# A change to a kernel

A Trainium2 kernel in Tile. Each change is traced through the code before it is run; then its result is given, and at the end why.

## The inputs

From the reference program:

~~~python
D_MODEL = 2048
BATCH = 1
SEQ = 512
DEPTH = 2
EPS = 1e-6
GRID_W = 64
HEAD_DIM = 128
ATTN_HEADS = D_MODEL // 256
KV_HEADS = max(1, ATTN_HEADS // 4)
ATTN_WIDTH = ATTN_HEADS * HEAD_DIM
KV_WIDTH = KV_HEADS * HEAD_DIM
Q_BLOCK = 128
ROPE_THETA = 10000.0
ROPE_HALF = HEAD_DIM // 2
LRU_WIDTH = D_MODEL // 2
LRU_BLOCKS = 8
LRU_BLOCK = LRU_WIDTH // LRU_BLOCKS
LRU_C = 8.0
CONV_W = 4
CONV_PAD = (2, 1)
EVEN_IN = ATTN_WIDTH + 2 * KV_WIDTH + ATTN_WIDTH + 2 * LRU_WIDTH
EVEN_MIX = ATTN_WIDTH + LRU_WIDTH
MLSTM_HEADS = 8
MLSTM_V_DIM = D_MODEL // MLSTM_HEADS
MLSTM_QK_DIM = MLSTM_V_DIM // 2
MLSTM_WIDTH = MLSTM_HEADS * MLSTM_V_DIM
MLSTM_QK_WIDTH = MLSTM_HEADS * MLSTM_QK_DIM
MLSTM_CHUNK = 128
N_GATE_SETS = 4
ODD_IN = 2 * MLSTM_QK_WIDTH + 3 * MLSTM_WIDTH + N_GATE_SETS * MLSTM_HEADS
N_EVEN = (DEPTH + 1) // 2
N_ODD = DEPTH // 2
kernel_name = 'hybrid_gqa_rglru_mlstm_encoder'
~~~

The reference program's inputs, by name, type and shape:

~~~text
x: float32 [1, 512, 2048]
norm_gain: float32 [2, 2048]
final_gain: float32 [2048]
even_w_in: float32 [1, 2048, 4608]
even_w_out: float32 [1, 2048, 2048]
q_norm_gain: float32 [1, 128]
k_norm_gain: float32 [1, 128]
conv_w: float32 [1, 4, 1024]
conv_b: float32 [1, 1024]
lru_wa: float32 [1, 2, 8, 128, 128]
lru_ba: float32 [1, 2, 1024]
lru_wx: float32 [1, 2, 8, 128, 128]
lru_bx: float32 [1, 2, 1024]
lru_lambda: float32 [1, 2, 1024]
odd_w_in: float32 [1, 2048, 8224]
odd_gate_bias: float32 [1, 4, 8]
odd_norm_gain: float32 [1, 2048]
odd_w_out: float32 [1, 2048, 2048]
~~~

## The kernel

This version passes the check below. Parts that the changes do not touch are left out, as marked.

~~~python
from collections import deque
from contextlib import ExitStack
import numpy as np
import concourse.bacc as bacc
import concourse.bass as bass
import concourse.tile as tile
from concourse import mybir
from concourse.bass_utils import run_bass_kernel_spmd
F32 = mybir.dt.float32
F32R = mybir.dt.float32r
I32 = mybir.dt.int32
AF = mybir.ActivationFunctionType
ALU = mybir.AluOpType
AX = mybir.AxisListType
P = 128
S = 512
D = 2048
NT = S // P
KT = D // P
NCH = KT // 2
EPS = 1e-6
SCALE = 128 ** -0.5
NEG = -1e30
SLOT = 1032
NSLOT = 37
PB_BA, PB_BX, PB_LAM, PB_CW, PB_CB = 0, 16, 32, 48, 80
PB_G1, PB_G2, PB_GN = 88, 104, 120
PB_GF = 136
PB_COLS = 152
class Builder:
    def __init__(self, ctx, tc, a):
# ... lines 32 to 34 left out
        self.cp = ent(tc.tile_pool(name="const", bufs=1))
        self.wp = ent(tc.tile_pool(name="wts", bufs=3))
        self.wq = ent(tc.tile_pool(name="wops", bufs=4))
        self.sp = ent(tc.tile_pool(name="slots", bufs=NSLOT))
        self.hp = ent(tc.tile_pool(name="halves", bufs=8))
        self.mp = ent(tc.tile_pool(name="small", bufs=4))
        self.bank = ent(tc.tile_pool(name="bulk", bufs=4, space=mem.PSUM))
        self.aux = ent(tc.tile_pool(name="aux", bufs=4, space=mem.PSUM))
        self.dp = ent(tc.tile_pool(name="dram", bufs=1, space=mem.DRAM))
        self.lanes = [deque(), deque()]
        self.uid = 0
    def name(self, s):
        self.uid += 1
        return f"{s}{self.uid}"
    def slot(self, s, dt=F32):
        return self.sp.tile([P, SLOT], dt, tag="slot", name=self.name(s))
    def slot2(self, s, dt=F32):
        return self.slot(s, dt)[:, 0:1024].rearrange("p (a b) -> p a b", a=2)
    def half(self, s, dt=F32):
        return self.hp.tile([P, 512], dt, tag="half", name=self.name(s))
    def psum(self, s, dt=F32):
        return self.aux.tile([P, 512], dt, tag="aux", name=self.name(s))
    def small(self, n, s, bufs=4):
        return self.mp.tile([P, n], F32, tag=f"sm_{s}", name=self.name(s), bufs=bufs)
    def const(self, shape, s, dt=F32):
        return self.cp.tile(shape, dt, tag=s, name=s)
    def add(self, lane, gen):
        self.lanes[lane].append(gen)
    def pump(self, lane, n=1):
        q = self.lanes[lane]
        while n > 0 and q:
            try:
                next(q[0])
                n -= 1
            except StopIteration:
                q.popleft()
    def drain_until(self, lane, cond):
        while not cond():
            assert self.lanes[lane], "nothing left to wait for"
            self.pump(lane)
    def rsqrt(self, dst, src, n):
        v = self.nc.vector
        b, c = self.small(n, f"rsb{n}", 2), self.small(n, f"rsc{n}", 2)
        v.tensor_scalar(out=b.bitcast(I32), in0=src.bitcast(I32), scalar1=1, scalar2=None,
                        op0=ALU.arith_shift_right)
        v.tensor_scalar(out=b.bitcast(I32), in0=b.bitcast(I32), scalar1=-1.0,
                        scalar2=float(0x5F3759DF), op0=ALU.mult, op1=ALU.add)
        for it in range(3):
            v.tensor_mul(c, b, b)
            v.scalar_tensor_tensor(out=c, in0=c, scalar=-0.5, in1=src, op0=ALU.mult, op1=ALU.mult)
            o = dst if it == 2 else b
            v.scalar_tensor_tensor(out=o, in0=c, scalar=1.5, in1=b, op0=ALU.add, op1=ALU.mult)
    def mean_rsqrt(self, dst, ssq, width, n):
        ms = self.small(n, f"ms{n}", 2)
        self.nc.vector.tensor_scalar(out=ms, in0=ssq, scalar1=1.0 / width, scalar2=EPS,
                                     op0=ALU.mult, op1=ALU.add)
        self.rsqrt(dst, ms, n)
        return ms
    def log1p_exp_neg_abs(self, x, n):
# ... lines 94 to 107 left out
        return q
    def split(self, h, l, x):
        self.nc.scalar.copy(h, x)
        self.nc.vector.tensor_sub(l, x, h.bitcast(F32))
    def mm(self, out, a, b, start, stop):
        self.nc.tensor.matmul(out, a, b, start=start, stop=stop)
    def tr(self, out, x, ident):
        self.nc.tensor.transpose(out, x, ident)
    def tr_split(self, oh, ol, xh, xl, view=None):
        for src, dst, eng in ((xh, oh, self.nc.scalar.copy), (xl, ol, self.nc.vector.tensor_copy)):
            ps = self.psum("tr", F32R)
            for i in range(4):
                c = slice(i * P, (i + 1) * P)
                self.tr(ps[:, c], src[:, c], self.identr)
            ps = ps.bitcast(F32)
            eng(dst, ps if view is None else view(ps))
    def mm3(self, out, ah, al, bh, bl, start=True, stop=True):
        self.mm(out, ah, bh, start=start, stop=False)
        self.mm(out, ah, bl, start=False, stop=False)
        self.mm(out, al, bh, start=False, stop=stop)
    def load_consts(self):
        nc, a = self.nc, self.a
        self.ident = self.const([P, P], "ident")
        self.identr = self.const([P, P], "identr", F32R)
        self.pb = self.const([P, PB_COLS], "pb")
        nc.scalar.dma_start(out=self.pb, in_=a["params"])
        nc.scalar.dma_start(out=self.ident, in_=a["ident"])
        nc.vector.tensor_copy(self.identr, self.ident)
        self.ones = self.const([P, P], "ones")
        nc.gpsimd.memset(self.ones, 1.0)
        self.rcol = self.const([P, NT], "rcol")
        self.rB = self.const([P, S], "rB")
        self.r2 = self.const([P, NT], "r2")
        self.r2s = self.const([P, NT], "r2s")
        self.ms2 = self.const([P, NT], "ms2")
        self.lamc = self.const([P, 16], "lamc")
        self.lamn = self.const([P, 16], "lamn")
        self.masks = self.const([P, 2, P], "masks")
        nc.scalar.dma_start(out=self.masks, in_=a["masks"].rearrange("m p f -> p m f"))
        self.gbias = self.const([P, 32], "gbias")
        nc.scalar.dma_start(out=self.gbias, in_=a["gate_bias"].partition_broadcast(P))
    def w_chunk(self, g, c):
        ap = g["w"]
        return ap[2 * c * P:(2 * c + 2) * P, :].rearrange("(j p) f -> p j f", p=P)
    def emit_load(self, i):
# ... lines 153 to 157 left out
        raw = self.wp.tile([P, 2, 512], F32, tag="raw", name=self.name("raw"))
        if g["lay"] == "W7":
# ... lines 160 to 165 left out
            return
        self.nc.sync.dma_start(out=raw, in_=self.w_chunk(g, c))
        self.raw[i] = raw
    def emit_split(self, i):
        if i >= len(self.steps):
            return
        g, c = self.steps[i]
        if g.get("pre"):
            g["pre"](c)
        raw = self.raw.pop(i)
        if g["lay"] == "W7":
            self.wsp[i] = self.w7_ops(*raw)
            return
        if g.get("resident") and c < 5:
            wh, wl = self.slot2("rwh", F32R), self.slot2("rwl", F32R)
        else:
            wh = self.wq.tile([P, 2, 512], F32R, tag="wh", name=self.name("wh"))
            wl = self.wq.tile([P, 2, 512], F32R, tag="wl", name=self.name("wl"))
        self.split(wh, wl, raw)
        self.wsp[i] = (wh, wl)
    def bulk_mm(self, g, ps, xs, ws, b, c):
        (xh, xl), (wh, wl) = xs, ws
        f = slice(b * P, (b + 1) * P)
        for j in range(2):
            st = c == 0 and j == 0
            sp = c == NCH - 1 and j == 1
            if g["lay"] == "T":
                self.mm3(ps, wh[:, j, f], wl[:, j, f], xh[:, j, :], xl[:, j, :], st, sp)
            else:
                self.mm3(ps, xh[:, j, f], xl[:, j, f], wh[:, j, :], wl[:, j, :], st, sp)
    def ahead(self, i, loads, splits):
        while self.nload <= i + loads:
            self.emit_load(self.nload)
            self.nload += 1
        while self.nsplit <= i + splits:
            self.emit_split(self.nsplit)
            self.nsplit += 1
    def run_steps(self, groups):
        self.steps = [(g, c) for g in groups for c in range(NCH)]
        self.raw, self.wsp = {}, {}
        self.nload = self.nsplit = 0
        self.ahead(0, 2, 1)
        i = 0
        for g in groups:
            if g["lay"] == "W7":
                self.run_w7(g, i)
                i += NCH
                continue
            g["ps"] = [None] * 4
            if g.get("resident"):
                self.run_last(g, i)
                i += NCH
                continue
            for c in range(NCH):
                self.ahead(i, 3, 2)
                ws = self.wsp.pop(i)
                for b in range(4):
                    if c == 0:
                        g["ps"][b] = self.bank.tile([P, 512], F32, tag="bulk", name=self.name("bk"))
                    self.bulk_mm(g, g["ps"][b], g["x"](c), ws, b, c)
                    if c < NCH - 1 and b == 1:
                        self.pump(0)
                if c == NCH - 1:
                    for b in range(4):
                        g["evac"](b, g["ps"][b])
                    if g.get("after"):
                        g["after"]()
                    self.pump(0)
                self.pump(1)
                i += 1
    W7 = ((0, "B", 0, 0, 0), (5, "T", 1, 0, 1), (2, "B", 1, 1, 0), (6, "T", 2, 1, 1),
          (7, "B", 3, 2, 1), (4, "T", 0, 2, 0), (3, "T", 3, 3, 0))
    def w7_sums(self, raw):
        po = self.nc.gpsimd
        s = self.slot("w7s")[:, 0:1024].rearrange("p (c q f) -> p c q f", c=2, q=4)
        r = raw.rearrange("p (c j) (h f) -> p c j h f", c=2, h=2)
        a11, a21, a12, a22 = (r[:, :, j, h, :] for j in range(2) for h in range(2))
        for q, x, y, op in ((0, a21, a22, ALU.add), (2, a11, a21, ALU.subtract),
                            (1, s[:, :, 0, :], a11, ALU.subtract), (3, a12, s[:, :, 1, :], ALU.subtract)):
            po.tensor_tensor(out=s[:, :, q, :], in0=x, in1=y, op=op)
        return s
    def w7_ops(self, raw, s):
        wh = self.wq.tile([P, 8, P], F32R, tag="wh", name=self.name("wh"))
        wl = self.wq.tile([P, 8, P], F32R, tag="wl", name=self.name("wl"))
        self.split(wh[:, 0:4, :], wl[:, 0:4, :], raw.rearrange("p j (h f) -> p (j h) f", h=2))
        self.split(wh[:, 4:8, :], wl[:, 4:8, :], s)
        return wh, wl
    def x7_ops(self, raw, first):
        po = self.nc.gpsimd
        x = raw.rearrange("p j (t s) -> p t j s", t=2)
        bh, bl, th, tl, ts = (self.slot(n, dt)[:, 0:1024].rearrange("p (q s) -> p q s", q=4) for n, dt in
                              (("bh", F32R), ("bl", F32R), ("th", F32R), ("tl", F32R), ("ts", F32)))
        po.tensor_tensor(out=ts[:, 0, :], in0=x[:, 1, 0, :], in1=x[:, 0, 0, :], op=ALU.subtract)
        po.tensor_tensor(out=ts[:, 2, :], in0=x[:, 1, 1, :], in1=x[:, 1, 0, :], op=ALU.subtract)
        po.tensor_tensor(out=ts[:, 1, :], in0=x[:, 1, 1, :], in1=ts[:, 0, :], op=ALU.subtract)
        po.tensor_tensor(out=ts[:, 3, :], in0=x[:, 0, 1, :], in1=ts[:, 1, :], op=ALU.subtract)
        b4 = [b.rearrange("p (t j) s -> p t j s", t=2) for b in (bh, bl)]
        if first:
            po.memset(bh[:, 2, :].bitcast(F32), 0.0)
            self.split(b4[0][:, 0], b4[1][:, 0], x[:, 0])
            self.split(bh[:, 3, :], bl[:, 3, :], x[:, 1, 1, :])
        else:
            self.split(b4[0], b4[1], x)
        self.split(th, tl, ts)
        return {"B": (bh, bl), "T": (th, tl)}
    def run_w7(self, g, i):
        pool, tag = (self.bank, "bulk") if g["f"] % 2 == 0 else (self.aux, "aux")
        ps = [None] * 4
        def product(n, c):
            a, kind, q, b, hf = self.W7[n]
            wh, wl = self.wsp[i + c]
            xh, xl = g["x"](c)[kind]
            out = ps[b][:, hf * 256:hf * 256 + 256]
            last = c == NCH - 1 and (b == 3 or n % 2 == 1)
            if c == 0 and b < 3 and n % 2 == 0:
                z = (xh[:, 0:4:2, :], xh[:, 1:3, :], xh[:, 2:4, :])[b]
                self.mm(ps[b].rearrange("p (h s) -> p h s", h=2), wh[:, a, :], z, start=True, stop=False)
            else:
                self.mm(out, wh[:, a, :], xh[:, q, :], start=c == 0 and b == 3, stop=False)
            self.mm(out, wh[:, a, :], xl[:, q, :], start=False, stop=False)
            self.mm(out, wl[:, a, :], xh[:, q, :], start=False, stop=last)
        for c in range(NCH):
            self.ahead(i + c, 4, 3)
            if c == 0:
                ps = [pool.tile([P, 512], F32, tag=tag, name=self.name("s7")) for _ in range(4)]
            for n in range(7):
                product(n, c)
                if c == NCH - 1 and (n % 2 or n == 6):
                    self.w7_evac(g, n // 2, ps[n // 2])
            self.wsp.pop(i + c)
            self.pump(0)
            self.pump(1)
        if g.get("after"):
            g["after"]()
    def w7_evac(self, g, b, ps):
        v, po = self.nc.vector, self.nc.gpsimd
        x = self.xres[g["f"]].rearrange("p f (t s) -> p (f t) s", t=2)
        p2 = ps.rearrange("p (h s) -> p h s", h=2)
        if b == 0:
# ... lines 305 to 313 left out
        elif b == 2:
            v.tensor_add(x[:, 1:4:2, :], x[:, 1:4:2, :], p2[:, 0:1, :].to_broadcast([P, 2, 256]))
            v.tensor_add(x[:, 1, :], x[:, 1, :], p2[:, 1, :])
        else:
            v.tensor_add(x[:, 2, :], x[:, 2, :], p2[:, 0, :])
            g["evac"]()
class Layer1(Builder):
    def x_load(self, src):
        def f(c):
            t = self.slot2("xr")
            self.nc.sync.dma_start(
                out=t, in_=src[2 * c * P:(2 * c + 2) * P, :].rearrange("(j p) s -> p j s", p=P))
            self.xraw[c] = t
        return f
    def x_split(self, c, lst, goff):
        nc = self.nc
        raw = self.xraw.pop(c)
        h, l = self.slot2("xh", F32R), self.slot2("xl", F32R)
        for j in range(2):
            k = 2 * c + j
            gcol = self.pb[:, goff + k:goff + k + 1]
            nc.scalar.activation(h[:, j, :], raw[:, j, :], AF.Copy, scale=gcol)
            nc.vector.scalar_tensor_tensor(out=l[:, j, :], in0=raw[:, j, :], scalar=gcol,
                                           in1=h[:, j, :].bitcast(F32), op0=ALU.mult, op1=ALU.subtract)
        lst.append((h, l))
        for j in range(2):
            self.square_acc(raw[:, j, :], raw[:, j, :], c == 0 and j == 0)
    def square_acc(self, sq, x, first):
        self.nc.scalar.activation(sq, x, AF.Square)
        if first:
            self.acc = self.half("acc")
            self.nc.gpsimd.tensor_copy(self.acc, sq)
        else:
            self.nc.gpsimd.tensor_tensor(out=self.acc, in0=self.acc, in1=sq, op=ALU.add)
    def row_rsqrt(self, dst, tiles):
        n = len(tiles)
        pc = self.psum("stc")
        for i, tt in enumerate(tiles):
            self.mm(pc[:, 2 * i:2 * i + 2], self.acc[:, tt * P:(tt + 1) * P], self.ones[:, 0:2],
                    start=True, stop=True)
        s = self.small(n, "rowss", 2)
        self.nc.vector.tensor_copy(s, pc[:, 0:2 * n:2])
        return self.mean_rsqrt(dst, s, D, n)
    def stats_gen(self):
        nc = self.nc
        self.row_rsqrt(self.rcol, range(NT))
        scr = self.dp.tile([NT, P], F32, tag="rscr", name="rscr")
        nc.sync.dma_start(out=scr.rearrange("t p -> p t"), in_=self.rcol)
        nc.sync.dma_start(out=self.rB.rearrange("p (t q) -> p t q", t=NT), in_=scr.partition_broadcast(P))
        yield
        self.rope_tables()
        yield
    def stats2_gen(self):
        v = self.nc.vector
        ms = self.row_rsqrt(self.r2, range(NT))
        v.tensor_mul(self.ms2, ms, self.r2)
        v.tensor_scalar(out=self.r2s, in0=self.r2, scalar1=SCALE, scalar2=None, op0=ALU.mult)
        yield
    def lam_prep(self):
        nc = self.nc
        lam = self.pb[:, PB_LAM:PB_LAM + 16]
        lp = self.log1p_exp_neg_abs(lam, 16)
        m = self.small(16, "lam_m", 1)
        nc.vector.tensor_scalar(out=m, in0=lam, scalar1=-1.0, scalar2=0.0, op0=ALU.mult, op1=ALU.max)
        nc.vector.tensor_add(m, m, lp)
        nc.vector.tensor_scalar(out=self.lamc, in0=m, scalar1=8.0, scalar2=None, op0=ALU.mult)
        nc.vector.tensor_scalar(out=self.lamn, in0=m, scalar1=-8.0, scalar2=None, op0=ALU.mult)
    def rope_tables(self):
        nc, a = self.nc, self.a
        cs = self.slot2("ropecs")
# ... lines 384 to 412 left out
    def tile_sumsq(self, dst, x, nh):
        nc = self.nc
        sq = self.half("sqt")[:, 0:nh * P]
        nc.scalar.activation(sq, x, AF.Square)
        nc.vector.tensor_reduce(out=dst, in_=sq.rearrange("p (h d) -> p h d", h=nh), op=ALU.add, axis=AX.X)
    def kv_evac(self, tt, ps):
        nc = self.nc
        if tt == 0:
            self.vh = self.slot("vh", F32R)[:, 0:1024].rearrange("p (t f) -> p t f", t=NT)
            self.vl = self.slot("vl", F32R)[:, 0:1024].rearrange("p (t f) -> p t f", t=NT)
            self.kraw = self.slot("kraw")[:, 0:1024].rearrange("p (t f) -> p t f", t=NT)
        r = self.rcol[:, tt:tt + 1]
        nc.scalar.activation(self.kraw[:, tt, :], ps[:, 0:256], AF.Copy, scale=r)
        nc.scalar.activation(self.vh[:, tt, :], ps[:, 256:512], AF.Copy, scale=r)
        nc.vector.scalar_tensor_tensor(out=self.vl[:, tt, :], in0=ps[:, 256:512], scalar=r,
                                       in1=self.vh[:, tt, :].bitcast(F32), op0=ALU.mult, op1=ALU.subtract)
# ... lines 429 to 456 left out
    def q_evac(self, g):
        def f(tt, ps):
            if tt == 0:
                self.qraw[g] = [None] * NT
            if tt % 2 == 0:
                s = self.slot2("qraw")
                self.qraw[g][tt], self.qraw[g][tt + 1] = s[:, 0, :], s[:, 1, :]
            self.nc.scalar.activation(self.qraw[g][tt], ps, AF.Copy, scale=self.rcol[:, tt:tt + 1])
        return f
# ... lines 466 to 540 left out
        def f(b, ps):
            nc = self.nc
            i = base + b // 2
            if b % 2 == 0:
                self.gate[i] = self.slot2("gate")
            gt = self.gate[i][:, b % 2, :]
            nc.vector.tensor_mul(gt, ps, self.rB)
            nc.scalar.activation(gt, gt, AF.Silu)
            if b % 2:
                self.gate_done.add(i)
                self.try_mix(i)
        return f
    def value_ready(self, i):
        self.value_done.add(i)
        if i not in self.gate_done:
            d = self.dp.tile([P, 2, S], F32, tag=f"mixd{i}", name=f"mixd{i}")
            self.nc.sync.dma_start(out=d, in_=self.mixv.pop(i))
            self.mixd[i] = d
        self.try_mix(i)
    def try_mix(self, i):
        if i in self.gate_done and i in self.value_done:
            if i in self.mixd:
                self.mixv[i] = self.slot2("mixr")
                self.nc.sync.dma_start(out=self.mixv[i], in_=self.mixd[i])
            self.nc.vector.tensor_mul(self.mixv[i], self.mixv[i], self.gate.pop(i))
            self.mixed.add(i)
    def xlru_evac(self, g):
        def f(b, ps):
            nc = self.nc
            i = 2 * g + b // 2
            if b % 2 == 0:
                self.xpad[i] = self.slot("xpad").rearrange("p (j s) -> p j s", j=2)
                nc.gpsimd.memset(self.xpad[i][:, :, 0:2], 0.0)
                nc.gpsimd.memset(self.xpad[i][:, :, 514:516], 0.0)
            nc.vector.tensor_mul(self.xpad[i][:, b % 2, 2:514], ps, self.rB)
        return f
    def lru_gen(self, i):
        nc, pb, v = self.nc, self.pb, self.nc.vector
        xp = self.xpad[i]
        xc = self.slot2("xc")
        hl, wh, wl = [None] * 2, [None] * 2, [None] * 2
        rr, ii = [None] * 2, [None] * 2
        def conv(j):
            b = 2 * i + j
            w = self.half("lwr")
            nc.sync.dma_start(out=w, in_=self.a["lru_w"][b])
            nc.scalar.activation(xc[:, j, :], xp[:, j, 0:512], AF.Identity,
                                 bias=pb[:, PB_CB + b:PB_CB + b + 1],
                                 scale=pb[:, PB_CW + 4 * b:PB_CW + 4 * b + 1])
            for t in range(1, 4):
                v.scalar_tensor_tensor(out=xc[:, j, :], in0=xp[:, j, t:t + 512],
                                       scalar=pb[:, PB_CW + 4 * b + t:PB_CW + 4 * b + t + 1],
                                       in1=xc[:, j, :], op0=ALU.mult, op1=ALU.add)
            hl[j] = self.slot2("xchl", F32R)
            self.split(hl[j][:, 0, :], hl[j][:, 1, :], xc[:, j, :])
            ws = self.slot2("lws", F32R)
            self.split(ws[:, 0, :], ws[:, 1, :], w)
            wh[j], wl[j] = ws[:, 0, :], ws[:, 1, :]
        def gates(j, d):
            b = 2 * i + j
            if d == 0:
                rr[j], ii[j] = self.slot2("lr"), self.slot2("li")
            for gi, (dst, off) in enumerate(((rr, PB_BA), (ii, PB_BX))):
                ps = self.psum("lg")
                ws = slice((2 * gi + d) * P, (2 * gi + d + 1) * P)
                self.mm3(ps, wh[j][:, ws], wl[j][:, ws], hl[j][:, 0, :], hl[j][:, 1, :])
                col = off + 2 * b + d
                v.tensor_scalar(out=dst[j][:, d, :], in0=ps, scalar1=pb[:, col:col + 1], scalar2=None, op0=ALU.add)
        conv(0)
        yield
# ... lines 611 to 626 left out
        for j in range(2):
            for d in range(2):
                nc.gpsimd.tensor_tensor(out=ii[j][:, d, :], in0=ii[j][:, d, :], in1=xc[:, j, :], op=ALU.mult)
        yield
        for j in range(2):
# ... lines 632 to 634 left out
            for d in range(2):
                e2 = self.half("le2")
                nc.gpsimd.tensor_tensor(out=e2, in0=rr[j][:, d, :], in1=rr[j][:, d, :], op=ALU.mult)
                v.scalar_tensor_tensor(out=tau[j][:, d, :], in0=e2, scalar=1.0, in1=tau[j][:, d, :],
                                       op0=ALU.add, op1=ALU.mult)
        yield
        yield
        for j in range(2):
            nc.scalar.activation(tau[j], tau[j], AF.Sqrt)
            nc.gpsimd.tensor_tensor(out=ii[j], in0=ii[j], in1=tau[j], op=ALU.mult)
        yield
        yield
        y = self.slot2("y")
        for j in range(2):
            v.tensor_tensor_scan(out=tau[j][:, 0, :], data0=rr[j][:, 0, :], data1=ii[j][:, 0, :],
                                 initial=0.0, op0=ALU.mult, op1=ALU.add)
            v.tensor_tensor_scan(out=tau[j][:, 1, ::-1], data0=rr[j][:, 1, ::-1], data1=ii[j][:, 1, ::-1],
                                 initial=0.0, op0=ALU.mult, op1=ALU.add)
            nc.gpsimd.tensor_tensor(out=y[:, j, :], in0=tau[j][:, 0, :], in1=tau[j][:, 1, :], op=ALU.add)
        self.mixv[4 + i] = y
        self.value_ready(4 + i)
        yield
    def mix_split(self, c):
        for ln in (0, 1):
            if c not in self.mixed:
                self.drain_until(ln, lambda: c in self.mixed or not self.lanes[ln])
        assert c in self.mixed
        self.ms.append(self.x7_ops(self.mixv.pop(c), not self.ms))
    def res_pre(self, f, src, first=None):
        def pre(c):
            if first:
                first(c)
            if c == 2:
                t = self.slot2("xres")
                self.nc.sync.dma_start(
                    out=t, in_=src[2 * f * P:(2 * f + 2) * P, :].rearrange("(j p) s -> p j s", p=P))
                self.xres[f] = t
        return pre
    def out_pre(self, fg, first, src):
        def f(c):
            if fg == 0:
                first(c)
            if c == 4:
                for i in (2 * fg, 2 * fg + 1):
                    t = self.slot2("xres")
                    self.nc.sync.dma_start(
                        out=t, in_=src[2 * i * P:(2 * i + 2) * P, :].rearrange("(j p) s -> p j s", p=P))
                    self.xres[i] = t
        return f
    def out1_evac(self, f):
        def evac():
            self.nc.sync.dma_start(
                out=self.x2d[2 * f * P:(2 * f + 2) * P, :].rearrange("(j p) s -> p j s", p=P),
                in_=self.xres.pop(f))
        return evac
class Layer2(Layer1):
    def gates_load(self):
        nc = self.nc
        raw = self.half("wgr").rearrange("p (k f) -> p k f", k=KT)
        nc.sync.dma_start(out=raw, in_=self.a["odd_w_in"][:, 8192:8224].rearrange("(k p) f -> p k f", p=P))
        self.wg = []
        for i in range(2):
            w = self.slot("wg", F32R)[:, 0:1024].rearrange("p (k f) -> p k f", k=8)
            nc.gpsimd.memset(w[:, :, 64:128].bitcast(F32), 0.0)
            self.split(w[:, :, 0:32], w[:, :, 32:64], raw[:, 8 * i:8 * i + 8, :])
            self.wg.append(w)
    def gates_gen(self):
        nc, v = self.nc, self.nc.vector
        ps = self.psum("gt")
        for k in range(KT):
            xh, xl = self.x2s[k // 2]
            self.mm(ps, self.wg[k // 8][:, k % 8, :], xh[:, k % 2, :], start=k == 0, stop=False)
            self.mm(ps, self.wg[k // 8][:, k % 8, :], xl[:, k % 2, :], start=False, stop=k == KT - 1)
            if k % 4 == 3:
                yield
# ... lines 710 to 712 left out
        ps = self.psum("gt")
        for tt in range(NT):
            self.tr(ps[:, tt * 64:(tt + 1) * 64], gt[0:64, tt * P:(tt + 1) * P], self.ident[0:64, 0:64])
        raw = self.half("gtr")[:, 0:256].rearrange("p (t f) -> p t f", t=NT)
# ... lines 717 to 727 left out
        pad = self.half("gpad")
        nc.gpsimd.memset(pad, 0.0)
        il = pad[:, 0:512].rearrange("p (w t f) -> p w t f", w=2, t=NT)
        for d in range(2):
# ... lines 732 to 735 left out
        for w in range(2):
            pt = self.psum("gT")
            for tt in range(NT):
                self.tr(pt[0:64, tt * P:(tt + 1) * P], il[:, w, tt, :], self.ident)
            rows.append(pt)
        fm = self.slot2("gfm")
        am = self.slot2("gam")
        oz = self.slot2("goz")
        nc.gpsimd.memset(fm[0:64], 0.0)
        nc.gpsimd.memset(oz[0:64, 0, :], 1.0)
        nc.gpsimd.memset(oz[0:64, 1, :], 0.0)
        F, M, a, em = fm[0:64, 0, :], fm[0:64, 1, :], am[0:64, 0, :], am[0:64, 1, :]
        lf = rows[1]
# ... lines 749 to 758 left out
        nc.scalar.activation(em, em, AF.Exp, scale=-1.0)
        v.tensor_scalar(out=F, in0=M, scalar1=-1.0, scalar2=None, op0=ALU.mult)
        self.negm = self.dp.tile([16, S], F32, tag="negm", name="negm")
        nc.sync.dma_start(out=self.negm[0:8, :], in_=F[0:8])
        nc.sync.dma_start(out=self.negm[8:16, :], in_=F[32:40])
        yield
        cols = []
        for w in range(2):
            pt = self.psum("gC")
            for tt in range(NT):
                self.tr(pt[:, tt * 64:(tt + 1) * 64], am[0:64, w, tt * P:(tt + 1) * P],
                                    self.ident[0:64, 0:64])
            cols.append(pt)
        self.acol = self.const([P, NT, 40], "acol")
        self.ecol = self.const([P, NT, 40], "ecol")
        nc.scalar.copy(self.acol, cols[0][:, 0:256].rearrange("p (t f) -> p t f", t=NT)[:, :, 0:40])
        for tt in range(NT):
            v.tensor_scalar(out=self.ecol[:, tt, :], in0=cols[1][:, tt * 64:tt * 64 + 40],
                            scalar1=self.ms2[:, tt:tt + 1], scalar2=None, op0=ALU.mult)
        yield
    def qk_evac(self, p):
        def f(b, ps):
            t = self.slot2("qk", F32R)
            self.split(t[:, 0, :], t[:, 1, :], ps)
            self.qk[p, b] = t
        return f
    def v_evac(self, p):
        def f(tt, ps):
            nc = self.nc
            t = self.slot("vv", F32R).rearrange("p (w h d) -> p w h d", w=2, h=2)
            r = self.r2[:, tt:tt + 1]
            v2 = ps.rearrange("p (h d) -> p h d", h=2)
            nc.scalar.activation(t[:, 0, :, 0:256], v2, AF.Copy, scale=r)
            nc.vector.scalar_tensor_tensor(out=t[:, 1, :, 0:256], in0=v2, scalar=r,
                                           in1=t[:, 0, :, 0:256].bitcast(F32), op0=ALU.mult, op1=ALU.subtract)
            nc.gpsimd.memset(t[:, 0, :, 256:258].bitcast(F32), 1.0)
            nc.gpsimd.memset(t[:, 1, :, 256:258].bitcast(F32), 0.0)
            self.v2[p, tt] = t
        return f
    def o_evac(self, p):
        def f(tt, ps):
            nc = self.nc
            if tt == 0:
                self.need_h(p)
                self.ssqh[p] = self.small(8, "ssqh", 2)
            hb = self.hfb[p][tt // 2][:, tt % 2, :]
            s = self.half("sig")
            nc.scalar.activation(s, ps, AF.Sigmoid, scale=self.r2[:, tt:tt + 1])
            nc.vector.tensor_mul(hb, hb, s)
            for h in range(2):
                hs = slice(h * 256, (h + 1) * 256)
                nc.scalar.activation(s[:, hs], hb[:, hs], AF.Square,
                                     accum_out=self.ssqh[p][:, 2 * tt + h:2 * tt + h + 1])
            if tt == NT - 1:
                self.rh[p] = self.small(8, "rh", 2)
                self.mean_rsqrt(self.rh[p], self.ssqh[p], 256, 8)
        return f
    def z_evac(self, p):
        def f(tt, ps):
            nc = self.nc
            hb = self.hfb[p][tt // 2][:, tt % 2, :]
            s = self.half("slz")
            nc.scalar.activation(s, ps, AF.Silu, scale=self.r2[:, tt:tt + 1])
            for h in range(2):
                hs = slice(h * 256, (h + 1) * 256)
                nc.vector.scalar_tensor_tensor(out=hb[:, hs], in0=hb[:, hs],
                                               scalar=self.rh[p][:, 2 * tt + h:2 * tt + h + 1],
                                               in1=s[:, hs], op0=ALU.mult, op1=ALU.mult)
        return f
    def hT_gen(self, p):
        nc = self.nc
        hb = self.hfb.pop(p)
        for j in range(4):
            k = 4 * p + j
# ... lines 833 to 836 left out
            if j % 2 == 0:
                t = self.slot2("hT")
            nc.scalar.activation(t[:, j % 2, :], ps, AF.Copy, scale=self.pb[:, PB_GN + k:PB_GN + k + 1])
            if j % 2:
                yield
                nc.sync.dma_start(out=self.hTd[(k - 1) * P:(k + 1) * P, :].rearrange("(j p) s -> p j s", p=P),
                                  in_=t)
                self.hT_stored.add(k // 2)
    def need_h(self, p):
        if p not in self.h_done:
            self.drain_until(0, lambda: p in self.h_done)
    def head_gen(self, p, e):
        nc, v = self.nc, self.nc.vector
        h = 2 * p + e
        q, k = self.qk.pop((p, e)), self.qk.pop((p, 2 + e))
        nm, dg = self.slot2("nm"), self.slot2("dg")
        nc.sync.dma_start(out=nm, in_=self.negm[h:16:8, :].partition_broadcast(P))
        for d in range(2):
            nc.gpsimd.tensor_tensor(out=dg[:, d, :].rearrange("p (b t) -> p b t", b=NT),
                                    in0=nm[:, d, :].rearrange("p (b t) -> p b t", b=NT),
                                    in1=self.masks[:, d, :].unsqueeze(1).to_broadcast([P, NT, P]), op=ALU.add)
# ... lines 858 to 865 left out
        for j in range(NT):
            lo, hi = j * P, (j + 1) * P
            ps = self.psum("ST")
            js = slice(lo, hi)
            self.mm3(ps, k[:, 0, js], k[:, 1, js], q[:, 0, :], q[:, 1, :])
            dd = self.slot("dd")
            nf, nb = 512 - lo, hi
# ... lines 873 to 883 left out
            v.scalar_tensor_tensor(out=dd[:, nf:nf + nb], in0=ps[:, 0:hi], scalar=rs, in1=dd[:, nf:nf + nb],
                                   op0=ALU.mult, op1=ALU.mult)
            self.split(wf[j][0], wf[j][1], dd[:, 0:nf])
            self.split(wb[j][0], wb[j][1], dd[:, nf:nf + nb])
            yield
        if e == 0:
            self.hfb[p] = [self.slot2("hfb") for _ in range(2)]
        for i in range(NT):
            pf, pk = self.psum("nf"), self.psum("nb")
            for j in range(i + 1):
                vv = self.v2[p, j]
                c = slice((i - j) * P, (i - j + 1) * P)
                self.mm3(pf[:, 0:258], wf[j][0][:, c], wf[j][1][:, c], vv[:, 0, e, :], vv[:, 1, e, :],
                         j == 0, j == i)
            for j in range(i, NT):
                vv = self.v2[p, j]
                c = slice(i * P, (i + 1) * P)
                self.mm3(pk[:, 0:258], wb[j][0][:, c], wb[j][1][:, c], vv[:, 0, e, :], vv[:, 1, e, :],
                         j == i, j == NT - 1)
            st = self.small(4, "den", 4)
            for d, ps in enumerate((pf, pk)):
                v.tensor_scalar(out=st[:, d:d + 1], in0=ps[:, 256:257], scalar1=-1.0, scalar2=None, op0=ALU.mult)
                v.scalar_tensor_tensor(out=st[:, d:d + 1], in0=ps[:, 256:257], scalar=st[:, d:d + 1],
                                       in1=self.ecol[:, i, 32 * d + h:32 * d + h + 1], op0=ALU.max, op1=ALU.max)
            v.reciprocal(st[:, 2:4], st[:, 0:2])
            hb = self.hfb[p][i // 2][:, i % 2, e * 256:(e + 1) * 256]
            nc.scalar.activation(hb, pf[:, 0:256], AF.Copy, scale=st[:, 2:3])
            v.scalar_tensor_tensor(out=hb, in0=pk[:, 0:256], scalar=st[:, 3:4], in1=hb, op0=ALU.mult, op1=ALU.add)
            yield
        if e == 1:
            self.h_done.add(p)
            for j in range(NT):
                self.v2.pop((p, j))
    def h_split(self, c):
        for ln in (0, 1):
            if c not in self.hT_stored:
                self.drain_until(ln, lambda: c in self.hT_stored or not self.lanes[ln])
        raw = self.slot2("hTr")
        self.nc.sync.dma_start(out=raw, in_=self.hTd[2 * c * P:(2 * c + 2) * P, :]
                               .rearrange("(j p) s -> p j s", p=P))
        h, l = self.slot2("hh", F32R), self.slot2("hl", F32R)
        self.split(h, l, raw)
        self.hs.append((h, l))
    def out2_evac(self, fg):
        def f(b, ps):
            i = 2 * fg + b // 2
            self.out2_add(4 * fg + b, slice(0, S), ps)
            for j in range(2):
                k = 2 * i + j
                if b % 2:
                    self.nc.gpsimd.tensor_scalar(out=self.xres[i][:, j, :], in0=self.xres[i][:, j, :],
                                                 scalar1=self.pb[:, PB_GF + k:PB_GF + k + 1], scalar2=1.0,
                                                 op0=ALU.mult, op1=ALU.mult)
        return f
    def out2_add(self, k, cs, ps):
        x3 = self.xres[k // 2][:, k % 2, cs]
        self.nc.vector.tensor_add(x3, x3, ps)
        sq = self.half("sq3")[:, cs]
        self.nc.scalar.activation(sq, x3, AF.Square)
        if k == 0:
            self.acc = self.half("acc3")
            self.nc.gpsimd.tensor_copy(self.acc[:, cs], sq)
        else:
            eng = self.nc.vector if k >= 12 else self.nc.gpsimd
            eng.tensor_tensor(out=self.acc[:, cs], in0=self.acc[:, cs], in1=sq, op=ALU.add)
    def run_last(self, g, i0):
        nc = self.nc
        for c in range(2, NCH):
            self.ahead(i0 + c, 1, 0)
        for hf in range(2):
            cs = slice(hf * 256, (hf + 1) * 256)
            for b in range(4):
                ps = self.bank.tile([P, 512], F32, tag="bulk", name=self.name("bk"))
                f = slice(b * P, (b + 1) * P)
                for c in range(NCH):
                    (xh, xl), (wh, wl) = g["x"](c), self.wsp[i0 + c]
                    for j in range(2):
                        self.mm3(ps[:, 0:256], wh[:, j, f], wl[:, j, f], xh[:, j, cs], xl[:, j, cs],
                                 c == 0 and j == 0, c == NCH - 1 and j == 1)
                    if c % 4 == 3:
                        self.pump(0)
                self.out2_add(12 + b, cs, ps[:, 0:256])
            r = self.small(2, "r3", 2)
            self.row_rsqrt(r, (2 * hf, 2 * hf + 1))
            dg = self.half("diag")[:, 0:256]
            for i in range(2):
                nc.vector.tensor_scalar(out=dg[:, i * P:(i + 1) * P], in0=self.ident, scalar1=r[:, i:i + 1],
                                        scalar2=None, op0=ALU.mult)
            pr = self.psum("rB")
            self.mm(pr[:, 0:256], self.ones, dg, start=True, stop=True)
            rb = self.half("rb3")[:, 0:256]
            nc.scalar.copy(rb, pr[:, 0:256])
            for i in (6, 7, 0, 1, 2, 3, 4, 5):
                for j in range(2):
                    k = 2 * i + j
                    x3 = self.xres[i][:, j, cs]
                    if k >= 12:
                        nc.vector.scalar_tensor_tensor(out=x3, in0=x3, scalar=self.pb[:, PB_GF + k:PB_GF + k + 1],
                                                       in1=rb, op0=ALU.mult, op1=ALU.mult)
                    else:
                        eng = nc.gpsimd if j and i % 2 else nc.vector
                        eng.tensor_tensor(out=x3, in0=x3, in1=rb, op=ALU.mult)
                (nc.sync if i % 2 else nc.scalar).dma_start(
                    out=self.a["out"][2 * i * P:(2 * i + 2) * P, cs].rearrange("(j p) s -> p j s", p=P),
                    in_=self.xres[i][:, :, cs])
    def build(self):
        a = self.a
        self.qraw, self.qT, self.xpad, self.gate, self.mixv, self.mixd = {}, {}, {}, {}, {}, {}
        self.gate_done, self.value_done, self.mixed = set(), set(), set()
        self.xres, self.xraw, self.x1s, self.x2s, self.ms, self.hs = {}, {}, [], [], [], []
        self.qk, self.v2, self.hfb, self.ssqh, self.rh = {}, {}, {}, {}, {}
        self.h_done, self.hT_stored = set(), set()
        self.rq = [self.const([P, 16], f"rq{g}") for g in range(2)]
        self.x2d = self.dp.tile([D, S], F32, tag="x2d", name="x2d")
        self.hTd = self.dp.tile([D, S], F32, tag="hTd", name="hTd")
        self.load_consts()
        w1, wo1, w2, wo2 = a["even_w_in"], a["even_w_out"], a["odd_w_in"], a["odd_w_out"]
        def grp(w, lo, lay, x, evac, **kw):
            return dict(w=w[:, lo:lo + 512], lay=lay, x=x, evac=evac, **kw)
        def kv_pre(c):
            self.x_split(c, self.x1s, PB_G1)
            if c == 4:
                self.lam_prep()
            if c == NCH - 1:
                add(0, self.stats_gen())
        def qk_pre(c):
            self.x_split(c, self.x2s, PB_G2)
            if c == NCH - 1:
                add(0, self.stats2_gen())
                add(0, self.gates_gen())
        x1, x2 = self.x1s.__getitem__, self.x2s.__getitem__
        mx, hx = self.ms.__getitem__, self.hs.__getitem__
        add = self.add
        groups = [grp(w1, 1024, "tok", x1, self.kv_evac, pre=kv_pre, ld=self.x_load(a["xT"]),
                      after=lambda: add(0, self.k_gen()))]
        def after_q(g):
            def f():
                add(0, self.q_gen(g))
                add(0, self.attn_gen(g))
            return f
        def after_lru(g):
            def f():
                add(1, self.lru_gen(2 * g))
                add(1, self.lru_gen(2 * g + 1))
            return f
        L = [grp(w1, 2560 + 512 * g, "T", x1, self.xlru_evac(g), after=after_lru(g)) for g in range(2)]
        Q = [grp(w1, 512 * g, "tok", x1, self.q_evac(g), after=after_q(g)) for g in range(2)]
        GA = [grp(w1, 1536 + 512 * g, "T", x1, self.gate_evac(2 * g)) for g in range(2)]
        GL = [grp(w1, 3584 + 512 * g, "T", x1, self.gate_evac(4 + 2 * g)) for g in range(2)]
        groups += [Q[0], L[0], L[1], Q[1], GL[0], GL[1], GA[0], GA[1]]
        order = [0, 1, 4, 5, 6, 7, 2, 3]
        built = iter(order)
        def mix_next():
            self.mix_split(next(built))
        def early(c):
            if c >= 2:
                mix_next()
        def late(c):
            if c >= 6:
                mix_next()
        groups[-1]["pre"] = early
        groups += [dict(w=wo1[:, 256 * f:256 * f + 256], lay="W7", f=f, order=order, x=mx, evac=self.out1_evac(f),
                        pre=self.res_pre(f, a["xT"], None if f else late)) for f in range(8)]
        groups[-3]["after"] = self.gates_load
        def qkw(p):
            g = grp(w2, 0, "T", x2, self.qk_evac(p))
            g["wqk"] = (256 * p, 1024 + 256 * p)
            if p == 0:
                g["pre"], g["ld"] = qk_pre, self.x_load(self.x2d)
            return g
        def after_v(p):
            def f():
                add(0, self.head_gen(p, 0))
                add(0, self.head_gen(p, 1))
            return f
        QK = [qkw(p) for p in range(4)]
        V = [grp(w2, 2048 + 512 * p, "tok", x2, self.v_evac(p), after=after_v(p)) for p in range(4)]
        O = [grp(w2, 4096 + 512 * p, "tok", x2, self.o_evac(p)) for p in range(4)]
        Z = [grp(w2, 6144 + 512 * p, "tok", x2, self.z_evac(p), after=lambda p=p: add(1, self.hT_gen(p)))
             for p in range(4)]
        groups += [QK[0], V[0], QK[1], V[1], O[0], Z[0], QK[2], V[2], O[1], Z[1], QK[3], V[3],
                   O[2], Z[2], O[3], Z[3]]
        groups += [grp(wo2, 512 * f, "T", hx, self.out2_evac(f), pre=self.out_pre(f, self.h_split, self.x2d),
                       resident=f == 3) for f in range(4)]
        self.run_steps(groups)
    def w_chunk(self, g, c):
        if "wqk" in g:
            lo = g["wqk"]
            w = self.a["odd_w_in"][2 * c * P:(2 * c + 2) * P, :]
            return [w[:, l:l + 256].rearrange("(j p) f -> p j f", p=P) for l in lo]
        return super().w_chunk(g, c)
    def emit_load(self, i):
        if i < len(self.steps) and "wqk" in self.steps[i][0]:
            g, c = self.steps[i]
            if g.get("ld"):
                g["ld"](c)
            raw = self.wp.tile([P, 2, 512], F32, tag="raw", name=self.name("raw"))
            for j, ap in enumerate(self.w_chunk(g, c)):
                self.nc.sync.dma_start(out=raw[:, :, 256 * j:256 * j + 256], in_=ap)
            self.raw[i] = raw
        else:
            super().emit_load(i)
_INS = ("xT", "params", "ident", "masks", "gate_bias", "rope_c", "rope_s", "qk_gain", "lru_w",
        "even_w_in", "even_w_out", "odd_w_in", "odd_w_out")
def _build(arrays):
    nc = bacc.Bacc("TRN2", target_bir_lowering=False, num_devices=1,
                   dynamic_dma_scratch_size=1024)
    a = {n: nc.dram_tensor(f"in_{n}_dram", arrays[n].shape, F32, kind="ExternalInput").ap() for n in _INS}
    a["out"] = nc.dram_tensor("out_dram", (D, S), F32, kind="ExternalOutput").ap()
    with tile.TileContext(nc) as tc:
        with ExitStack() as ctx:
            b = Layer2(ctx, tc, a)
            b.build()
    return nc
def _rope_tables():
    t = np.arange(S)
    half = 64
    inv = np.float32(10000.0) ** (-np.arange(0, half, 2, dtype=np.float32) / np.float32(half))
    row = (t // 64).astype(np.float32)[:, None] * inv
    col = (t % 64).astype(np.float32)[:, None] * inv
    c = np.concatenate([np.cos(row), np.cos(row), np.cos(col), np.cos(col)], axis=1)
    s = np.concatenate([-np.sin(row), np.sin(row), -np.sin(col), np.sin(col)], axis=1)
    return np.ascontiguousarray(c, np.float32), np.ascontiguousarray(s, np.float32)
def _swap(g):
    return g.reshape(2, 2, 32)[:, ::-1].reshape(128)
def kernel(**inputs):
    i = {k: np.asarray(v) for k, v in inputs.items()}
    x = i["x"][0]
    def cols(v):
        return v.reshape(-1, P).T
    def cols2(v):
        return v.reshape(2, 8, P).transpose(2, 1, 0).reshape(P, 16)
# ... lines 1116 to 1120 left out
    s = np.arange(P)
    masks = np.stack([np.where(s[:, None] <= s[None, :], 0.0, NEG),
                      np.where(s[:, None] >= s[None, :], 0.0, NEG)]).astype(np.float32)
    rc, rs = _rope_tables()
    gq, gk = i["q_norm_gain"][0], i["k_norm_gain"][0]
# ... lines 1126 to 1145 left out
~~~

## The check

Each version is built for the chip and then run in the instruction-level simulator with its race detector on. The run must end, and the outputs must be finite and agree with the reference within bounds. A version can fail by a data race, a semaphore race, a deadlock, NaN or inf, wrong values, a read of memory that it has not written, or a refusal by the build. The simulator fills memory that was never written with NaN and refuses most reads of bytes that still belong to an earlier tile. Tile gives a tile its slot at its first write; tiles of one tag take their slots in the order in which the code first writes them, while other ready work may be reordered; a deadlock over slots is found when the kernel is built.

## Change 1, to the kernel above

~~~diff
--- before.py
+++ after.py
@@ -670,10 +670,8 @@
                     out=t, in_=src[2 * f * P:(2 * f + 2) * P, :].rearrange("(j p) s -> p j s", p=P))
                 self.xres[f] = t
         return pre
-    def out_pre(self, fg, first, src):
+    def out_pre(self, fg, src):
         def f(c):
-            if fg == 0:
-                first(c)
             if c == 4:
                 for i in (2 * fg, 2 * fg + 1):
                     t = self.slot2("xres")
@@ -921,23 +919,35 @@
         raw = self.slot2("hTr")
         self.nc.sync.dma_start(out=raw, in_=self.hTd[2 * c * P:(2 * c + 2) * P, :]
                                .rearrange("(j p) s -> p j s", p=P))
-        h, l = self.slot2("hh", F32R), self.slot2("hl", F32R)
-        self.split(h, l, raw)
-        self.hs.append((h, l))
-    def out2_evac(self, fg):
-        def f(b, ps):
-            i = 2 * fg + b // 2
-            self.out2_add(4 * fg + b, slice(0, S), ps)
+        first = not self.hs
+        self.hs.append(self.x7_ops(raw, first))
+        if first:
+            self.b12 = self.b12_split(raw)
+    def b12_split(self, raw):
+        b = self.const([P, 2, 256], "b12", F32R)
+        self.split(b[:, 0, :], b[:, 1, :], raw[:, 0, 256:512])
+        return b[:, 0, :], b[:, 1, :]
+    def h_op(self, c, j, hf):
+        if c == 0 and j == 0 and hf == 1:
+            return self.b12
+        return tuple(t[:, 2 * hf + j, :] for t in self.hs[c]["B"])
+    def out2_evac(self, f):
+        def evac():
+            x = self.xres[f]
             for j in range(2):
-                k = 2 * i + j
-                if b % 2:
-                    self.nc.gpsimd.tensor_scalar(out=self.xres[i][:, j, :], in0=self.xres[i][:, j, :],
-                                                 scalar1=self.pb[:, PB_GF + k:PB_GF + k + 1], scalar2=1.0,
-                                                 op0=ALU.mult, op1=ALU.mult)
-        return f
+                k = 2 * f + j
+                self.out2_square(k, slice(0, S))
+                self.nc.gpsimd.tensor_scalar(out=x[:, j, :], in0=x[:, j, :], scalar2=1.0, op0=ALU.mult,
+                                             scalar1=self.pb[:, PB_GF + k:PB_GF + k + 1], op1=ALU.mult)
+            self.nc.sync.dma_start(out=self.x3d[2 * f * P:(2 * f + 2) * P, :].rearrange("(j p) s -> p j s", p=P),
+                                   in_=self.xres.pop(f))
+        return evac
     def out2_add(self, k, cs, ps):
         x3 = self.xres[k // 2][:, k % 2, cs]
         self.nc.vector.tensor_add(x3, x3, ps)
+        self.out2_square(k, cs)
+    def out2_square(self, k, cs):
+        x3 = self.xres[k // 2][:, k % 2, cs]
         sq = self.half("sq3")[:, cs]
         self.nc.scalar.activation(sq, x3, AF.Square)
         if k == 0:
@@ -948,7 +958,13 @@
             eng.tensor_tensor(out=self.acc[:, cs], in0=self.acc[:, cs], in1=sq, op=ALU.add)
     def run_last(self, g, i0):
         nc = self.nc
-        for c in range(2, NCH):
+        for c in self.hs:
+            c.pop("T")
+        for i in range(6):
+            self.xres[i] = self.slot2("xres")
+            nc.scalar.dma_start(out=self.xres[i], in_=self.x3d[2 * i * P:(2 * i + 2) * P, :]
+                                .rearrange("(j p) s -> p j s", p=P))
+        for c in range(NCH):
             self.ahead(i0 + c, 1, 0)
         for hf in range(2):
             cs = slice(hf * 256, (hf + 1) * 256)
@@ -956,9 +972,10 @@
                 ps = self.bank.tile([P, 512], F32, tag="bulk", name=self.name("bk"))
                 f = slice(b * P, (b + 1) * P)
                 for c in range(NCH):
-                    (xh, xl), (wh, wl) = g["x"](c), self.wsp[i0 + c]
+                    wh, wl = self.wsp[i0 + c]
                     for j in range(2):
-                        self.mm3(ps[:, 0:256], wh[:, j, f], wl[:, j, f], xh[:, j, cs], xl[:, j, cs],
+                        xh, xl = g["x"](c, j, hf)
+                        self.mm3(ps[:, 0:256], wh[:, j, f], wl[:, j, f], xh, xl,
                                  c == 0 and j == 0, c == NCH - 1 and j == 1)
                     if c % 4 == 3:
                         self.pump(0)
@@ -996,6 +1013,7 @@
         self.rq = [self.const([P, 16], f"rq{g}") for g in range(2)]
         self.x2d = self.dp.tile([D, S], F32, tag="x2d", name="x2d")
         self.hTd = self.dp.tile([D, S], F32, tag="hTd", name="hTd")
+        self.x3d = self.dp.tile([D, S], F32, tag="x3d", name="x3d")
         self.load_consts()
         w1, wo1, w2, wo2 = a["even_w_in"], a["even_w_out"], a["odd_w_in"], a["odd_w_out"]
         def grp(w, lo, lay, x, evac, **kw):
@@ -1063,8 +1081,20 @@
              for p in range(4)]
         groups += [QK[0], V[0], QK[1], V[1], O[0], Z[0], QK[2], V[2], O[1], Z[1], QK[3], V[3],
                    O[2], Z[2], O[3], Z[3]]
-        groups += [grp(wo2, 512 * f, "T", hx, self.out2_evac(f), pre=self.out_pre(f, self.h_split, self.x2d),
-                       resident=f == 3) for f in range(4)]
+        h_built = iter(range(NCH))
+        def h_next():
+            self.h_split(next(h_built))
+        def early2(c):
+            if c >= 2:
+                h_next()
+        def late2(c):
+            if c >= 6:
+                h_next()
+        groups[-1]["pre"] = early2
+        groups += [dict(w=wo2[:, 256 * f:256 * f + 256], lay="W7", f=f, order=range(NCH), x=hx,
+                        evac=self.out2_evac(f), pre=self.res_pre(f, self.x2d, None if f else late2))
+                   for f in range(6)]
+        groups.append(grp(wo2, 1536, "T", self.h_op, None, resident=True, pre=self.out_pre(3, self.x2d)))
         self.run_steps(groups)
     def w_chunk(self, g, c):
         if "wqk" in g:
~~~

### Trace

1. The hunks, in order.
 - `out_pre` loses `first`; it only loads xres at `c == 4`.
 - `h_split` now calls `x7_ops(raw, first)` (tag "slot", five tiles a chunk, one temporary). The first call also fills a const `b12` [P,2,256] F32R.
 - `h_op` selects [P,256] operands by (c, j, hf).
 - `out2_evac` becomes a W7 evac: square, gain, store of xres to DRAM `x3d`.
 - `out2_square` is split out of `out2_add`.
 - `run_last` drops "T", reloads xres 0..5 from `x3d` on the scalar queue, runs `ahead` from c = 0, and takes operands from `g["x"](c, j, hf)`.
 - `build` adds `x3d`, gives Z[3] `pre = early2`, adds six W7 groups on wo2, and makes the last group resident with columns 1536..2047.

2. Does the chunk order match? `early2` fires for c = 2..7 of Z[3] and builds h 0..5; `late2` fires at c = 6, 7 of group f = 0 and builds 6, 7. The iterator runs 0..7, so `hs[c]` holds chunk c, and `order=range(NCH)` gives the weights the same order. The W7 lines of `emit_load` are left out; a range indexes and iterates like the list used before.

3. Is hT stored before `h_split` needs it? h 0..5 belong to p = 0..2, whose `hT_gen` is added after Z[0], Z[1], Z[2], all before Z[3]. h 6 and 7 need p = 3, added by the `after` of Z[3]. `h_split(6)` is emitted at f = 0, c = 3 (`ahead(i + c, 4, 3)`), later than that `after`. `drain_until` then runs lane 1; lane 0 is empty by then. The assert cannot fire.

4. Operand contents. `x7_ops` views raw as [p, t, j, s], and bh as (t j), so index q = 2t + j; `h_op` uses `2 * hf + j`, which agrees. For chunk 0, `bh[:, 2]` is zeroed and `bl[:, 2]` is never written. Who reads q = 2 of chunk 0? W7 takes B at q = 0, 1, 3 only; the start=True matmuls read xh q2 as the intended zero half. In `run_last` c = 0, j = 0, hf = 1 is exactly q = 2, and there `return self.b12` substitutes `raw[:, 0, 256:512]`, the right data. The unwritten bl quarter is never read.

5. PSUM accumulation. For b = 0..2 the c = 0 matmul with start=True covers all 512 columns through z, with zero in the other half. For b = 3 only columns 0..255 are started and read. The Trainium skill says `first_mm` clears bits of a whole bank; every group has its own [P,512] tile, hence its own bank. Groups alternate bulk (f even) and aux (f odd). Could aux starve at f = 1? `hT_gen(3)` has emitted all its transposes by `h_split(7)` in f = 0, and the other lanes are empty. f = 5 uses aux; `run_last` uses bulk, released by f = 4, and later takes aux after f = 5 is evacuated.

6. Slots: 37. Are tiles freed by Python references? `x1s` (16 slots), `ms` (32) and `x2s` (16) are never cleared in the passing version and total more than 37, so release follows the last accessor.
 Z[3], trip t: x2s chunks t..7 hold 16 − 2t, and h holds 4t before the new chunk. At t = 5: 6 + 20 + hTr 1 + five new = 32, hfb[3] 2, one w7s = 35.
 f = 0, c = 3: h 24, w7s 2, xres 1, hfb at most 2, hTr 1, five new = 35; an hT tile still draining leaves at most 37, and its store needs none of the later slots.
 f = 0, c = 4: h 28, w7s 2 (steps 7 and f = 1 c = 0), xres 1, hTr 1, five new = 37. hfb and hT are finished by tasks already emitted. It fits exactly.
 Middle groups: 32 + w7s 2 + two xres = 36.

7. Slots at the tail. At f = 5, c = 5, 6, 7 resident chunks 0, 1, 2 take six. The static sum 32 + 1 + 6 = 39 exceeds 37; does it block for ever? T of chunk c has its last reader in trip c of f = 5. At trip 7 the T tiles of chunks 0..6 (14 slots) have readers already emitted, none depending on the waiting split. They free. In `run_last`: B 16, resident 10, xres 8 = 34. Resident chunks 5..7 take three of four wh/wl buffers. No cycle.

8. `run_last` loop: `ahead(i0 + c, 1, 0)` for c = 0..7 only extends counters; splits 0..2 already exist. The c = 4 split calls `out_pre(3)`, which loads xres 6 and 7. The final call asks for a load past the last step, as the old range also did, and that guard in `emit_load` is left out.

9. `x3d`: rows 0..1535 are stored by evacs f = 0..5 and read for the same i. It is a Tile DRAM tile, so read-after-write gets a semaphore wait; the Trainium skill warns that one queue alone does not order two DMAs, and here store (sync) and reload (scalar) are on different queues, so that tracked wait is what counts. `self.xres.pop(f)` happens after both squares. A scalar-queue reload waits on stores whose producers were emitted earlier, so nothing loops.

10. Arithmetic. Squares read x before the gain tensor_scalar overwrites it (tracked). For k < 12 the gain is applied once, then `rb` at the end; k ≥ 12 gets both at the end. `acc` starts at k = 0 (f = 0, j = 0) and collects k 0..11 from evacs, 12..15 from `out2_add`. `w7_evac` calls evac at b = 3, reached last (n = 6). GpSimd touches only SBUF here. The 256 columns of wo2 per f match rows 2f, 2f + 1 of the output.

11. Space: b12 adds 2,048 B per partition. Slots 37 × 4,128 = 152,736; raw 12,288; wh/wl 32,768; halves 16,384: 214,176. Printed consts come to about 7,000 and printed small tiles to about 1,000, giving about 222,200, then about 224,300 with b12. Trn2's 229,376 less the 1,024 B scratch is 228,352. Some small tiles lie in left-out lines, so the margin of about 4.1 KB is not closed fully; no printed line exceeds it.

12. Weighing. Ordering, operand contents, PSUM and slots close on printed lines. The riskiest new access is B's quarter 2 of chunk 0, closed by `return self.b12`; the tightest resource is 37 slots at f = 0, c = 4, which fits. The remaining doubt is the unseen part of the space total. The forecast is a pass.

Verdict before the run: it passes the check (chance of passing: 82 in 100).

### Result

The version passed the check.

## Why change 1 passed

A near version deadlocked:

~~~text
DeadlockException: Deadlock detected!
Tile hT1922_12749 (needed by I-12750, InstMatmult from kernel.py::115) is waiting for a slot of tag 'aux' of pool 'aux' (bufs=4); all of that tag's slots are held by s71918_12723, s71919_12724, s71920_12725, s71921_12726.
Tile raw1962_13025 (needed by I-13026, InstDMACopy from kernel.py::162) is waiting for a slot of tag 'raw' of pool 'wts' (bufs=3); all of that tag's slots are held by raw1927_12790, raw1939_12866, raw1951_12942.
Tile wh1956_12978 (needed by I-12980, InstTensorCopy from kernel.py::110) is waiting for a slot of tag 'wh' of pool 'wops' (bufs=4); all of that tag's slots are held by wh1937_12839, wh1947_12888, wh1949_12915, wh1953_12949.
[cut]
~~~

From that version to this one:

~~~diff
--- before.py
+++ after.py
@@ -270,5 +270,5 @@
         return {"B": (bh, bl), "T": (th, tl)}
     def run_w7(self, g, i):
-        pool, tag = (self.bank, "bulk") if (g["f"] + g.get("flip", 0)) % 2 == 0 else (self.aux, "aux")
+        pool, tag = (self.bank, "bulk") if g["f"] % 2 == 0 else (self.aux, "aux")
         ps = [None] * 4
         def product(n, c):
@@ -1093,5 +1093,5 @@
         groups[-1]["pre"] = early2
         groups += [dict(w=wo2[:, 256 * f:256 * f + 256], lay="W7", f=f, order=range(NCH), x=hx,
-                        flip=1, evac=self.out2_evac(f), pre=self.res_pre(f, self.x2d, None if f else late2))
+                        evac=self.out2_evac(f), pre=self.res_pre(f, self.x2d, None if f else late2))
                    for f in range(6)]
         groups.append(grp(wo2, 1536, "T", self.h_op, None, resident=True, pre=self.out_pre(3, self.x2d)))
~~~

The easiest place to break was bank sharing at the first new W7 group. `run_w7` takes four `s7` tiles at c = 0 and keeps them until each output block is evacuated at c = 7. During that group `self.pump(1)` still advances `hT_gen(3)`, whose transposes need `aux` tiles, and chunk 7 of h comes from them.

Here `if g["f"] % 2 == 0` gives f = 0 the `bulk` pool, so all four `aux` slots stay free for the transposes. f = 1 takes `aux` only after h 7 has been built.

With `flip=1` the near version put f = 0 on `aux`. Its message says tile `hT1922` waits for `aux` (bufs=4), all held by `s71918` to `s71921`. Those four must wait for the last chunk, and that chunk for the hT tile: a cycle. `hT1922` is likely the j = 2 transpose, asked for at the first pump of f = 0. The `raw` and `wh` waits look like its consequences. The rule, that a tile waits while its tag's slots are held, stands in the message. Found at build, the cycle gives no program to run.

The trace in hindsight. The forecast was right. Step 5 decided it: f = 0 sits on `bulk`, and hT's transposes are emitted before f = 1 takes `aux`. It asked about f = 1, while f = 0 is where the parity matters.

Step 8 is false: "only extends counters". For c = 3..7 `ahead` emits splits 3..7 and, up to c = 6, loads 4..7; for c = 0..2 it does nothing.

Step 3's "`drain_until` then runs lane 1" rests on left-out lines of `hT_gen`; by the printed yields, pumps at Z[3] c = 7 and f = 0 c = 0, 1 have already stored chunks 6 and 7.

Steps 2, 8 and 11 also leaned on left-out lines. The pass settles space, the 37 slots and the load past the end for the build and simulator; a chip was not run.

To carry over. When a change adds a group that holds all slots of a PSUM tag until its last chunk, check whether a generator still pending must take that tag to produce one of those chunks.
